# A change to a kernel

A Trainium2 kernel in Tile for eight cores. Each change is traced through the code before it is run; then its result is given, and at the end why.

## The inputs

From the reference program:

~~~python
D_MODEL = 1024
BATCH = 1
SEQ = 512
DEPTH = 1
HEAD_DIM = 64
D_MIX = D_MODEL
SWA_WIDTH = D_MIX // 2
MOBA_WIDTH = D_MIX - SWA_WIDTH
SWA_Q_HEADS = SWA_WIDTH // HEAD_DIM
SWA_KV_HEADS = 2
SWA_KV_WIDTH = SWA_KV_HEADS * HEAD_DIM
MOBA_HEADS = MOBA_WIDTH // HEAD_DIM
N_HEADS_TOTAL = SWA_Q_HEADS + MOBA_HEADS
WINDOW = 128
SWA_BLOCK = 128
MOBA_BLOCK = 256
MOBA_TOPK = 3
MOBA_QCHUNK = 32
NUM_BUCKETS = 32
MAX_DISTANCE = 1024
PLE_DIM = 256
RMS_EPS = 1e-6
IN_SPLITS = (SWA_WIDTH, SWA_KV_WIDTH, SWA_KV_WIDTH, SWA_WIDTH,
             MOBA_WIDTH, MOBA_WIDTH, MOBA_WIDTH, MOBA_WIDTH)
IN_COLS = sum(IN_SPLITS)
kernel_name = "hybrid_swa_sink_moba_t5bias_ple"
_drawn_inputs = setup_float32
def setup_float32(seed: int = 0) -> dict:
    key = jax.random.key(0)
    ks = jax.random.split(key, 12)
    f32 = jnp.float32
    return {
        "x": jax.random.normal(ks[0], (BATCH, SEQ, D_MODEL), f32),
        "p": jax.random.normal(ks[1], (DEPTH, BATCH, SEQ, PLE_DIM), f32),
        "norm_in": 1.0 + 0.02 * jax.random.normal(ks[2], (DEPTH, D_MODEL), f32),
        "w_in": jax.random.normal(ks[3], (DEPTH, D_MODEL, IN_COLS), f32) * D_MODEL ** -0.5,
        "sinks": 0.5 * jax.random.normal(ks[4], (DEPTH, SWA_Q_HEADS), f32),
        "rel_bias": 0.5 * jax.random.normal(ks[5], (NUM_BUCKETS, N_HEADS_TOTAL), f32),
        "w_out": jax.random.normal(ks[6], (DEPTH, D_MIX, D_MODEL), f32) * D_MIX ** -0.5,
        "ple_norm": 1.0 + 0.02 * jax.random.normal(ks[7], (DEPTH, D_MODEL), f32),
        "w_ple_gate": jax.random.normal(ks[8], (DEPTH, D_MODEL, D_MODEL), f32) * D_MODEL ** -0.5,
        "w_ple_proj": jax.random.normal(ks[9], (DEPTH, PLE_DIM, D_MODEL), f32) * (0.5 * PLE_DIM ** -0.5),
        "final_norm": 1.0 + 0.02 * jax.random.normal(ks[10], (D_MODEL,), f32),
    }
def setup_float32(seed=0):
    import zlib
    import numpy as np
    out = dict(_drawn_inputs(seed))
    spreads = {}
    factors = {'norm_in': 8.0,
     'sinks': 54.619,
     'ple_norm': 64.0,
     'final_norm': 8.539,
     'p': 7.411,
     'w_ple_gate': 8.0,
     'w_ple_proj': 7.444}
    for name, (base, spread) in spreads.items():
        noise = np.random.default_rng([zlib.crc32(name.encode()), seed]).standard_normal(out[name].shape)
        drawn = base * np.exp(spread * noise) if base else spread * noise
        out[name] = __import__('jax').numpy.asarray(drawn.astype(out[name].dtype))
    for name, factor in factors.items():
        out[name] = (out[name] * factor).astype(out[name].dtype)
    return out
def setup_inputs():
    return {k: jnp.asarray(v).astype(jnp.bfloat16) for k, v in setup_float32(0).items()}
~~~

## The kernel

This version passes the check below.

~~~python
import math
from contextlib import ExitStack
import numpy as np
import ml_dtypes
import concourse.bass as bass
import concourse.tile as tile
from concourse import mybir
from concourse.kernels.custom_comms.operand import get_peer_info
from concourse.libnrt import PhysicalAddress, logical_to_physical_core_id
F32 = mybir.dt.float32
BF = mybir.dt.bfloat16
F16 = mybir.dt.float16
F32R = mybir.dt.float32r
ALU = mybir.AluOpType
ACTF = mybir.ActivationFunctionType
AX = mybir.AxisListType
GROUPS = [list(range(8))]
NEG = -1.0e30
EPS = 1e-6
MS = 1.0 / 64.0
def input_shard_spec():
    return {}
def _bucket(d):
    n = max(int(d), 0)
    if n < 16:
        return n
    v = np.float32(np.log(np.float32(n) / np.float32(16))) / np.float32(math.log(1024 / 16)) * np.float32(16)
    return min(16 + int(v), 31)
def _onehots():
    oh = np.zeros((33, 1024), np.float32)
    for y in range(640):
        d = 511 - y
        if d >= 0:
            oh[_bucket(d), y] = 1.0
        else:
            oh[32, y] = NEG
    for y in range(384):
        d = 255 - y
        if 0 <= d < 128:
            oh[_bucket(d), 640 + y] = 1.0
        else:
            oh[32, 640 + y] = NEG
    return oh.astype(ml_dtypes.bfloat16)
def _consts():
    c = np.zeros((128, 256), np.float32)
    c[:, 0:128] = np.eye(128)
    c[:, 128:256] = np.eye(128)[::-1]
    return c.astype(ml_dtypes.bfloat16)
def kernel(tc, ins, outs):
    nc = tc.nc
    x = ins["x"][0]
    p = ins["p"][0][0]
    w_in = ins["w_in"][0]
    w_out = ins["w_out"][0]
    w_gate = ins["w_ple_gate"][0]
    w_proj = ins["w_ple_proj"][0]
    out = outs[0][0]
    oh_d = nc.inline_tensor(_onehots(), "bias_onehot")
    cst_d = nc.inline_tensor(_consts(), "const_mats")
    rv_d = nc.dram_tensor("rv_scratch", [1024], BF)
    engs = {mybir.EngineType.PE, mybir.EngineType.Activation, mybir.EngineType.DVE,
            mybir.EngineType.Pool, mybir.EngineType.SP}
    with (
        tc.sbuf_pool(name="sb", bufs=1) as sb,
        tc.sbuf_pool(name="att", bufs=2) as att,
        tc.psum_pool(name="ps", bufs=1) as ps,
        tc.manual_schedule(engines=engs),
        ExitStack() as stack,
    ):
        def bank(i, shape, dt, name):
            return ps.tile(shape, dt, name=name, tag="b%d" % i)
        def warm(b_, n_, w=512):
            w_ = bank(b_, [128, 512], F32, "wrm")
            for _ in range(n_):
                nc.tensor.matmul(w_[:, 0:w], zt[:, 0:128], zt[:, 0:w], start=True, stop=True)
        def hold(dma, after):
            tc.add_manual_dep(dma.ins, after.ins.name, mybir.DependencyInfo(mybir.DependencyClass.Sync, mybir.DependencyReason.DATA), reason="keep the DMA engines free for the exchange")
        tab = sb.tile([33, 16], BF, name="tab")
        nc.vector.memset(tab[:], 1.0)
        zt = sb.tile([128, 512], BF, name="zt")
        nc.vector.memset(zt[:], 0.0)
        tl = sb.tile([128, 1], F32, name="tl")
        nc.scalar.activation(tl[:], zt[:, 0:1], ACTF.Exp)
        nc.scalar.dma_start(out=tab[0:32, :], in_=ins["rel_bias"][:, :])
        oh = sb.tile([33, 1024], BF, name="oh")
        nc.scalar.dma_start(out=oh[:], in_=oh_d[:, :])
        gg = sb.tile([16, 128], BF, name="gg")
        nc.gpsimd.dma_start(out=gg[0:8, :], in_=ins["norm_in"][0].rearrange("(k p) -> k p", p=128))
        nc.gpsimd.dma_start(out=gg[8:16, :], in_=ins["ple_norm"][0].rearrange("(k p) -> k p", p=128))
        cst = sb.tile([128, 256], BF, name="cst")
        xs = sb.tile([128, 4, 1024], BF, name="xs")
        for t in range(4):
            nc.sync.dma_start(out=xs[:, t, :], in_=x[t * 128:(t + 1) * 128, :])
            if t == 0:
                nc.sync.dma_start(out=cst[:], in_=cst_d[:, :])
        pid = nc.sync.partition_id()
        warm(7, 6)
        ident = cst[:, 0:128]
        anti = cst[:, 128:256]
        pidg = nc.gpsimd.partition_id()
        tc2 = sb.tile([33, 2], BF, name="tc2")
        nc.gpsimd.tensor_copy(out=tc2[:].rearrange("p (s o) -> p s o", o=1),
                              in_=tab[:].rearrange("p (s h) -> p s h", s=2)[:, :, bass.ds(pidg, 1)])
        id32 = sb.tile([128, 128], F32, name="id32")
        nc.gpsimd.tensor_copy(out=id32[:], in_=ident)
        id16 = sb.tile([128, 128], F16, name="id16")
        nc.gpsimd.tensor_copy(out=id16[:], in_=ident)
        mhalf = sb.tile([128, 4], F32, name="mhalf")
        nc.gpsimd.memset(mhalf[:], -0.5)
        sel = sb.tile([4, 4, 128], F32R, name="sel")
        nc.gpsimd.tensor_copy(out=sel[:], in_=ident[0:4, 0:4].unsqueeze(2).broadcast_to([4, 4, 128]))
        idm = sb.tile([32, 32], BF, name="idm")
        nc.gpsimd.tensor_scalar(out=idm[:], in0=cst[0:32, 0:32], scalar1=MS, scalar2=None, op0=ALU.mult)
        sink = sb.tile([128, 8], BF, name="sink")
        nc.gpsimd.dma_start(out=sink[:], in_=ins["sinks"][0:1, :].broadcast_to([128, 8]))
        mA = [sb.tile([128, 8, 32], F16, name="mA%d" % c) for c in range(2)]
        ev = [sb.tile([128, 2, 1024], BF, name="ev%d" % c) for c in range(2)]
        cc = stack.enter_context(tc.collective(replica_groups=GROUPS, shared_outs=[t[:] for t in mA + ev], sems=7))
        W = sb.tile([128, 8, 8, 64], BF, name="W")
        SEG = [(0, 1), (1280, 1), (512, 4), (1792, 1), (768, 1), (2816, 1), (640, 4), (2304, 1)]
        def load_w(s):
            o, dv = SEG[s]
            h = pid if dv == 1 else pid // 4
            nc.sync.dma_start(
                out=W[:, :, s, :],
                in_=w_in[:, o:o + 512 // dv].rearrange("(k p) c -> p k c", p=128)[:, :, bass.ds(h * 64, 64)],
            )
        TB = sb.tile([128, 512], BF, name="TB")
        TS = sb.tile([128, 256], BF, name="TS")
        BB = sb.tile([128, 512], BF, name="BB")
        BS = sb.tile([128, 256], BF, name="BS")
        za = [sb.tile([128, 257], F32, name="za%d" % i) for i in range(2)]
        nsk = sb.tile([128, 1], F32, name="nsk")
        rvc = sb.tile([128, 8], F32, name="rvc")
        rv = sb.tile([8, 128], BF, name="rv")
        wo = sb.tile([128, 8, 1024], BF, name="wo")
        wg = sb.tile([128, 8, 1024], BF, name="wg")
        wp = sb.tile([128, 2, 1024], BF, name="wp")
        xm = sb.tile([32, 2, 1024], BF, name="xm")
        pm = sb.tile([32, 2, 256], BF, name="pm")
        fn = sb.tile([128, 256], BF, name="fn")
        xg = sb.tile([128, 8, 512], F16, name="xg")
        ss = sb.tile([128, 5], F32, name="ss")
        sqj = sb.tile([128, 1024], BF, name="sqj")
        sqj2 = sb.tile([128, 1024], BF, name="sqj2")
        rm = sb.tile([128, 4], F32, name="rm")
        r1 = sb.tile([128, 4], F32, name="r1")
        rh = sb.tile([128, 4], F32, name="rh")
        rT = sb.tile([4, 128], F32R, name="rT")
        rbc = sb.tile([128, 512], F32, name="rbc")
        gf = sb.tile([128, 16], F32, name="gf")
        xt = [bank(k, [128, 2, 512], BF, "xt%d" % k) for k in range(4)]
        def xpose(t, ks=range(8)):
            for k in ks:
                nc.tensor.transpose(xt[k // 2][:, k % 2, t * 128:(t + 1) * 128], xs[:, t, k * 128:(k + 1) * 128], ident)
        def sq_act(t, c0, c1, o):
            nc.scalar.activation(sqj[:, c0:c1], xs[:, t, c0:c1], ACTF.Square, accum_out=ss[:, o:o + 1])
        def sq_dve(t, c0, c1, o):
            nc.vector.scalar_tensor_tensor(
                out=sqj2[:, c0:c1], in0=xs[:, t, c0:c1], scalar=1.0, in1=xs[:, t, c0:c1],
                op0=ALU.mult, op1=ALU.mult, accum_out=ss[:, o:o + 1])
        xpose(0)
        sq_act(0, 0, 1024, 0)
        sq_dve(1, 0, 1024, 1)
        xpose(1)
        rvp = bank(6, [128, 8], F32, "rvp")
        for j in range(8):
            h = 1 if j < 5 else 0
            nc.tensor.matmul(rvp[:, j:j + 1], oh[:, j * 128:(j + 1) * 128], tc2[:, h:h + 1], start=(j == 0), stop=True, skip_group_check=True)
        gps = bank(4, [128, 16], BF, "gps")
        nc.tensor.transpose(gps[:], gg[:], ident[0:16, 0:16])
        nc.vector.tensor_copy(out=rvc[:], in_=rvp[:])
        nc.vector.tensor_copy(out=gf[:], in_=gps[:])
        xpose(2, range(0, 5))
        rvt = bank(5, [8, 128], F32, "rvt")
        nc.tensor.transpose(rvt[:], rvc[:], id32[:])
        nc.vector.tensor_copy(out=rv[:], in_=rvt[:])
        xpose(2, range(5, 8))
        sq_act(2, 0, 1024, 2)
        xpose(3)
        sq_dve(3, 0, 512, 3)
        sq_act(3, 512, 1024, 4)
        warm(7, 3)
        KO = [0, 2, 1, 3, 4, 6, 5, 7]
        for n_, k in enumerate(KO):
            src = xt[k // 2][:, k % 2, :]
            if k in (0, 1, 6):
                nc.scalar.activation(xg[:, k, :], src, ACTF.Copy, scale=gf[:, k:k + 1])
            else:
                nc.vector.tensor_scalar(out=xg[:, k, :], in0=src, scalar1=gf[:, k:k + 1], scalar2=None, op0=ALU.mult)
            if n_ == 1:
                nc.vector.tensor_tensor(out=ss[:, 3:4], in0=ss[:, 3:4], in1=ss[:, 4:5], op=ALU.add)
                nc.vector.tensor_scalar(out=rm[:], in0=ss[:, 0:4], scalar1=1.0 / 1024, scalar2=EPS, op0=ALU.mult, op1=ALU.add)
                nc.gpsimd.tensor_tensor(out=r1[:], in0=rm[:], in1=mhalf[:], op=ALU.pow)
                nc.gpsimd.tensor_scalar(out=nsk[:], in0=sink[:, bass.ds(pidg, 1)], scalar1=-1.0, scalar2=None, op0=ALU.mult)
                for i in range(2):
                    nc.gpsimd.tensor_copy(out=za[i][:, 256:257], in_=nsk[:])
        for s in range(5):
            load_w(s)
        nc.sync.dma_start(out=rv_d[:].rearrange("(a b) -> a b", a=8), in_=rv[:])
        for s in range(5, 6):
            load_w(s)
        rva = rv_d[:]
        nc.sync.dma_start(out=TB[:], in_=bass.AP(rva.tensor, 0, [[1, 128], [1, 512]]))
        nc.sync.dma_start(out=TS[:], in_=bass.AP(rva.tensor, 640, [[1, 128], [1, 256]]))
        for s in range(6, 8):
            load_w(s)
        big = []
        for k in range(0, 8, 2):
            for h in range(2):
                big.append(nc.sync.dma_start(
                    out=wo[h * 64:(h + 1) * 64, k:k + 2],
                    in_=w_out[h * 512 + k * 64:h * 512 + (k + 2) * 64, :].rearrange("(s p) n -> p s n", p=64),
                ))
        for k in range(8):
            big.append(nc.sync.dma_start(out=wg[:, k, :], in_=w_gate[k * 128:(k + 1) * 128, :]))
        for k in range(2):
            big.append(nc.sync.dma_start(out=wp[:, k, :], in_=w_proj[k * 128:(k + 1) * 128, :]))
        for n in range(4, len(big)):
            hold(big[n], big[n - 4])
        qT = sb.tile([128, 512], F16, name="qT")
        kT = sb.tile([128, 512], F16, name="kT")
        qps = bank(4, [128, 512], F32, "qps")
        kps = [bank(5, [128, 256], F32, "kps0"), bank(7, [128, 256], F32, "kps1")]
        for k in KO:
            nc.tensor.matmul(qps[:], W[:, k, 0:2, :].rearrange("p a b -> p (a b)"), xg[:, k, :], start=(k == KO[0]), stop=(k == KO[-1]))
            if k == KO[-2]:
                rtp = bank(6, [4, 128], F32, "rtp")
                nc.tensor.transpose(rtp[:], r1[:], id32[:])
        nc.vector.tensor_copy(out=rT[:], in_=rtp[:])
        rbp = bank(0, [128, 512], F32, "rbp")
        for c in range(2):
            for k in KO:
                nc.tensor.matmul(kps[c][:], W[:, k, 2:4, :].rearrange("p a b -> p (a b)"), xg[:, k, c * 256:(c + 1) * 256], start=(k == KO[0]), stop=(k == KO[-1]))
                if c == 0 and k == KO[3]:
                    for t in range(4):
                        nc.tensor.matmul(rbp[:, t * 128:(t + 1) * 128], sel[:, t, :], rT[:], start=True, stop=True)
                if c == 1 and k == KO[3]:
                    bsp = bank(6, [128, 256], F32, "bsp")
                    nc.tensor.matmul(bsp[:], anti, TS[:], start=True, stop=True)
                    bbp = bank(1, [128, 512], F32, "bbp")
                    nc.tensor.matmul(bbp[:], anti, TB[:], start=True, stop=True)
        nc.scalar.copy(rbc[:], rbp[:])
        nc.scalar.activation(BS[:], bsp[:], ACTF.Copy, scale=-1.0)
        nc.scalar.activation(BB[:], bbp[:], ACTF.Copy, scale=-1.0)
        nc.vector.tensor_scalar(out=rh[:], in0=r1[:], scalar1=0.5 * MS, scalar2=None, op0=ALU.mult)
        f1 = sb.tile([128, 32], F32, name="f1")
        fold = sb.tile([128, 4, 32], F32, name="fold")
        nc.vector.tensor_reduce(f1[:], ident.rearrange("p (b m) -> p m b", m=32), axis=AX.X, op=ALU.add)
        nc.gpsimd.dma_start(out=xm[:], in_=x.rearrange("(c n) f -> n c f", c=2)[bass.ds(pidg * 32, 32)])
        nc.gpsimd.dma_start(out=pm[:], in_=p.rearrange("(c n) f -> n c f", c=2)[bass.ds(pidg * 32, 32)])
        for q in range(4):
            nc.gpsimd.dma_start(
                out=fn[q * 32:(q + 1) * 32, :],
                in_=ins["final_norm"][q * 256:(q + 1) * 256].unsqueeze(0).broadcast_to([32, 256]),
            )
        nc.gpsimd.tensor_copy(out=fold[:], in_=f1[:].unsqueeze(1).broadcast_to([128, 4, 32]))
        def evac_q(c):
            cs = slice(c * 256, (c + 1) * 256)
            nc.vector.scalar_tensor_tensor(out=qT[:, cs], in0=qps[:, cs], scalar=-0.125, in1=rbc[:, cs], op0=ALU.mult, op1=ALU.mult)
        def evac_k(c):
            cs = slice(c * 256, (c + 1) * 256)
            nc.vector.tensor_tensor(out=kT[:, cs], in0=kps[c][:], in1=rbc[:, cs], op=ALU.mult)
        v = sb.tile([128, 4, 128], F16, name="v")
        g = sb.tile([128, 4, 128], F32, name="g")
        th = sb.tile([128, 4, 128], F32, name="th")
        sg = sb.tile([128, 4, 128], F32, name="sg")
        vgp = {}
        def proj(c, s, tl_=(0, 1)):
            if 0 in tl_:
                vgp[c, s] = bank(s // 2 - 2, [128, 2, 128], F32, "vg%d%d" % (c, s))
            for t in tl_:
                for k in range(8):
                    nc.tensor.matmul(
                        vgp[c, s][:, t, :], xg[:, k, (2 * c + t) * 128:(2 * c + t + 1) * 128],
                        W[:, k, s:s + 2, :].rearrange("p a b -> p (a b)"),
                        start=(k == 0 and t == 0), stop=(k == 7), skip_group_check=True,
                    )
        def half(c):
            return slice(2 * c, 2 * c + 2)
        def v_evac(c):
            nc.vector.tensor_tensor(out=v[:, half(c)], in0=vgp[c, 6][:], in1=rh[:, half(c)].unsqueeze(2).broadcast_to([128, 2, 128]), op=ALU.mult)
        def g_evac(c):
            nc.vector.tensor_tensor(out=g[:, half(c)], in0=vgp[c, 4][:], in1=r1[:, half(c)].unsqueeze(2).broadcast_to([128, 2, 128]), op=ALU.mult)
        def g_tanh(c):
            nc.scalar.activation(th[:, half(c)], g[:, half(c)], ACTF.Tanh, scale=0.5)
        def g_silu(c):
            nc.vector.scalar_tensor_tensor(out=sg[:, half(c)], in0=th[:, half(c)], scalar=1.0, in1=g[:, half(c)], op0=ALU.add, op1=ALU.mult)
        mixT = [sb.tile([128, 256], F16, name="mixT%d" % c) for c in range(2)]
        st = {}
        def lo_(i):
            return 0 if i else 128
        def scores(i):
            n = 128 * (i + 1)
            lo = lo_(i)
            Sa = bank(2 + 2 * (i % 2), [128, 256], F32, "Sa%d" % i)
            Sb = bank(3 + 2 * (i % 2), [128, 512], F32, "Sb%d" % i)
            nc.tensor.matmul(Sa[:, lo:256], qT[0:64, i * 128:(i + 1) * 128], kT[0:64, 128 * (i - 1) + lo:128 * (i + 1)], start=True, stop=True)
            nc.tensor.matmul(Sb[:, 0:n], qT[64:128, i * 128:(i + 1) * 128], kT[64:128, 0:n], start=True, stop=True)
            st[i] = dict(Sa=Sa, Sb=Sb)
            st[i]["nm"] = att.tile([128, 2], F32, name="nm")
            st[i]["sums"] = att.tile([128, 2], F32, name="sums")
        def max_a(i):
            lo = lo_(i)
            nc.vector.tensor_tensor_reduce(out=za[i % 2][:, lo:256], in0=st[i]["Sa"][:, lo:256], in1=BS[:, lo:256],
                                           scale=1.0, scalar=nsk[:], op0=ALU.add, op1=ALU.min, accum_out=st[i]["nm"][:, 0:1])
        def max_b(i):
            n = 128 * (i + 1)
            st[i]["zb"] = att.tile([128, 512], F32, name="zb")
            nc.vector.tensor_tensor_reduce(out=st[i]["zb"][:, 0:n], in0=st[i]["Sb"][:, 0:n], in1=BB[:, 512 - n:512],
                                           scale=1.0, scalar=3.0e38, op0=ALU.add, op1=ALU.min, accum_out=st[i]["nm"][:, 1:2])
        def exp_a(i):
            d, lo = st[i], lo_(i)
            d["Pa"] = att.tile([128, 257], F16, name="Pa")
            nc.scalar.activation(d["Pa"][:, lo:257], za[i % 2][:, lo:257], ACTF.Exp, bias=d["nm"][:, 0:1], scale=-1.0, accum_out=d["sums"][:, 0:1])
        def exp_b(i):
            d, n = st[i], 128 * (i + 1)
            d["Pb"] = att.tile([128, 512], F16, name="Pb")
            nc.scalar.activation(d["Pb"][:, 0:n], d["zb"][:, 0:n], ACTF.Exp, bias=d["nm"][:, 1:2], scale=-1.0, accum_out=d["sums"][:, 1:2])
        def ptrans(i):
            d = st[i]
            j0 = 0 if i else 1
            PT = bank(6 + i % 2, [128, 6, 128], F16, "PT%d" % i)
            d["PT"] = PT
            if i == 3:
                d["PT2"] = bank(0, [128, 3, 128], F16, "PTx")
            for j in range(j0, 2):
                nc.tensor.transpose(PT[:, j, :], d["Pa"][:, j * 128:(j + 1) * 128], id16[:])
            for j in range(i + 1):
                o = d["PT2"][:, j - 1, :] if i == 3 and j > 0 else PT[:, 2 + j, :]
                nc.tensor.transpose(o, d["Pb"][:, j * 128:(j + 1) * 128], id16[:])
        def pt_copy(i, act=False):
            d = st[i]
            j0, PT = (0 if i else 1), d["PT"]
            d["PTs"] = att.tile([128, 6, 128], F16, name="PTs")
            if i == 3:
                nc.scalar.copy(d["PTs"][:, 0:3, :], PT[:, 0:3, :])
                nc.vector.tensor_copy(out=d["PTs"][:, 3:6, :], in_=d["PT2"][:])
            elif act:
                nc.scalar.copy(d["PTs"][:, j0:3 + i, :], PT[:, j0:3 + i, :])
            else:
                nc.vector.tensor_copy(out=d["PTs"][:, j0:3 + i, :], in_=PT[:, j0:3 + i, :])
        def recip(i):
            d = st[i]
            d["rs"] = att.tile([128, 2], F32, name="rs")
            nc.vector.reciprocal(out=d["rs"][:], in_=d["sums"][:])
        def scale_gate(i):
            c = i // 2
            if i % 2 == 0:
                st["sgr", c] = att.tile([128, 4, 64], F32, name="sgr")
            h = 2 * (i % 2)
            nc.gpsimd.tensor_tensor(
                out=st["sgr", c][:, h:h + 2, :], in0=sg[:, i, :].rearrange("p (s d) -> p s d", s=2),
                in1=st[i]["rs"][:].unsqueeze(2).broadcast_to([128, 2, 64]), op=ALU.mult)
        def pv(i):
            d, c = st[i], i // 2
            PTs = d["PTs"]
            j0 = 0 if i else 1
            if i % 2 == 0:
                st["O", c] = bank(6, [128, 4, 64], F32, "O%d" % c)
            O = st["O", c]
            h = 2 * (i % 2)
            for j in range(j0, 2):
                nc.tensor.matmul(O[:, h, :], PTs[:, j, :], v[:, i - 1 + j, 0:64], start=(j == j0), stop=(j == 1), skip_group_check=True)
            for j in range(i + 1):
                nc.tensor.matmul(O[:, h + 1, :], PTs[:, 2 + j, :], v[:, j, 64:128], start=(j == 0), stop=(j == i), skip_group_check=True)
        def mix_(c):
            st["mix", c] = att.tile([128, 256], F16, name="mix")
            nc.vector.tensor_tensor(out=st["mix", c][:].rearrange("p (s d) -> p s d", s=4), in0=st["O", c][:], in1=st["sgr", c][:], op=ALU.mult)
        def mtrans(c):
            mT = bank(7, [128, 256], F16, "mT%d" % c)
            for i in range(2):
                nc.tensor.transpose(mT[:, i * 128:(i + 1) * 128], st["mix", c][:, i * 128:(i + 1) * 128], id16[:])
            st["last", c] = nc.vector.tensor_copy(out=mixT[c][:], in_=mT[:])
        yb = [sb.tile([128, 256], BF, name="yb%d" % c) for c in range(2)]
        pmT = sb.tile([128, 2, 2, 32], BF, name="pmT")
        s2 = {}
        def ple_t():
            pT2 = bank(2, [128, 2, 2, 32], BF, "pT2")
            for c in range(2):
                for k in range(2):
                    nc.tensor.transpose(pT2[:, c, k, :], pm[:, c, k * 128:(k + 1) * 128], ident[0:32, 0:32])
            nc.vector.tensor_copy(out=pmT[:], in_=pT2[:])
        def ple_mm(c):
            s2["pp", c] = bank(2 + c, [128, 256], F32, "pp%d" % c)
            for k in range(2):
                for q in range(4):
                    nc.tensor.matmul(s2["pp", c][q * 32:(q + 1) * 32, :], pmT[:, c, k, :], wp[:, k, q * 256:(q + 1) * 256],
                                     start=(k == 0), stop=(k == 1))
        def out_mm(c):
            px = bank(4 + c, [128, 256], F32, "px%d" % c)
            for q in range(4):
                nc.tensor.matmul(px[q * 32:(q + 1) * 32, :], idm[:], xm[:, c, q * 256:(q + 1) * 256], start=True, stop=False)
            for s in range(8):
                for q in range(4):
                    nc.tensor.matmul(px[q * 32:(q + 1) * 32, :], mA[c][:, s, :], wo[:, s, q * 256:(q + 1) * 256], start=False, stop=(s == 7))
            s2[c] = dict(px=px)
        def out_ev(c):
            px = s2[c]["px"]
            x1h = att.tile([128, 256], F16, name="x1h")
            nc.vector.tensor_copy(out=x1h[:], in_=px[:])
            sq2 = att.tile([128, 2], F32, name="sq2")
            junk = att.tile([128, 256], BF, name="junk")
            nc.scalar.activation(junk[:], x1h[:], ACTF.Square, accum_out=sq2[:, 0:1])
            s2[c].update(sq2=sq2, junk=junk, x1h=x1h)
        def norm_t(c):
            d = s2[c]
            x1p = bank(3, [128, 2, 128], F16, "x1p%d" % c)
            for j in range(2):
                nc.tensor.transpose(x1p[:, j, :], d["x1h"][:, j * 128:(j + 1) * 128], id16[:])
            d["x1T"] = att.tile([128, 2, 4, 32], F16, name="x1T")
            g2v = gf[:, 8:16].rearrange("p (q j) -> p j q", j=2).unsqueeze(3).broadcast_to([128, 2, 4, 32])
            nc.vector.tensor_tensor(out=d["x1T"][:], in0=x1p[:].rearrange("p j (q r) -> p j q r", q=4), in1=g2v, op=ALU.mult)
        def norm_r(c):
            d = s2[c]
            fp = bank(c, [128, 1], F32, "fpa%d" % c)
            nc.tensor.matmul(fp[:], fold[:].rearrange("p a b -> p (a b)"), d["sq2"][:, 0:1], start=True, stop=True)
            rm2 = att.tile([128, 1], F32, name="rm2")
            nc.vector.tensor_scalar(out=rm2[:], in0=fp[:], scalar1=4.0 / 1024, scalar2=EPS / 1024, op0=ALU.mult, op1=ALU.add)
            d["r2"] = att.tile([128, 1], F32, name="r2")
            nc.gpsimd.tensor_tensor(out=d["r2"][:], in0=rm2[:], in1=mhalf[:, 0:1], op=ALU.pow)
        def gate(c, ks):
            d = s2[c]
            if ks[0] == 0:
                d["pg"] = bank(6 + c, [128, 256], F32, "pg%d" % c)
            for k in ks:
                for q in range(4):
                    nc.tensor.matmul(d["pg"][q * 32:(q + 1) * 32, :], d["x1T"][:, k % 2, k // 2, :], wg[:, k, q * 256:(q + 1) * 256], start=(k == 0), stop=(k == 7))
        def gate_tanh(c):
            d = s2[c]
            d["tg"] = att.tile([128, 256], F32, name="tg")
            nc.scalar.activation(d["tg"][:], d["pg"][:], ACTF.Tanh, scale=d["r2"][:])
        def fin_u(c):
            d = s2[c]
            d["u"] = att.tile([128, 256], F32, name="u")
            nc.vector.scalar_tensor_tensor(out=d["u"][:], in0=d["tg"][:], scalar=1.0, in1=s2["pp", c][:], op0=ALU.add, op1=ALU.mult)
        def fin_y(c):
            d = s2[c]
            d["y"] = att.tile([128, 256], F32, name="y")
            nc.vector.scalar_tensor_tensor(out=d["y"][:], in0=d["u"][:], scalar=0.5 * MS, in1=d["px"][:], op0=ALU.mult, op1=ALU.add)
            nc.scalar.activation(d["junk"][:], d["y"][:], ACTF.Square, accum_out=d["sq2"][:, 1:2])
        def fin_f(c, eng):
            d = s2[c]
            d["yf"] = att.tile([128, 256], F32, name="yf")
            eng.tensor_tensor(out=d["yf"][:], in0=d["y"][:], in1=fn[:], op=ALU.mult)
        def fin_r(c):
            d = s2[c]
            fq = bank(c, [128, 1], F32, "fpb%d" % c)
            nc.tensor.matmul(fq[:], fold[:].rearrange("p a b -> p (a b)"), d["sq2"][:, 1:2], start=True, stop=True)
            rm3 = att.tile([128, 1], F32, name="rm3")
            nc.vector.tensor_scalar(out=rm3[:], in0=fq[:], scalar1=4.0 / 4096, scalar2=EPS / 4096, op0=ALU.mult, op1=ALU.add)
            d["r3"] = att.tile([128, 1], F32, name="r3")
            nc.gpsimd.tensor_tensor(out=d["r3"][:], in0=rm3[:], in1=mhalf[:, 0:1], op=ALU.pow)
        def fin_o(c):
            d = s2[c]
            nc.vector.tensor_scalar(out=yb[c][:], in0=d["yf"][:], scalar1=d["r3"][:], scalar2=None, op0=ALU.mult)
        def place(arm, r):
            lg = arm.logical - arm.logical % 8 + r
            return PhysicalAddress.from_phys(logical_to_physical_core_id(lg, arm.node_id_4), node_id=arm.node_id_4)
        def link(arm, r):
            return get_peer_info(place(arm, r), place(arm, 0))
        def to_root(arm, cc, c):
            r = arm.logical % 8
            to = link(arm, r)
            sem = cc.sems[2 + 2 * c + r // 4].sem
            row = r % 4 * 32
            cc.remote_dma_fused([bass.RemoteDMATransfer(dma_engine_mask=to.peer_dma_mask, pieces=[
                ([bass.Src(yb[c][q * 32:(q + 1) * 32, :])],
                 [bass.Dst(ev[c][row:row + 32, r // 4, q * 256:(q + 1) * 256], rid=to.peer_routing_id, pnc=to.peer_pid, write_sem=sem)])
                for q in range(4)])], local_sem=cc.sems[6])
        def engines(arm, r):
            return bin(link(arm, r).peer_dma_mask).count("1")
        ov = out.rearrange("(c h r) f -> c h r f", c=2, h=2)
        evac_q(0)
        evac_q(1)
        evac_k(0)
        scores(0)
        max_a(0)
        max_b(0)
        exp_a(0)
        exp_b(0)
        scores(1)
        max_a(1)
        max_b(1)
        exp_a(1)
        exp_b(1)
        evac_k(1)
        proj(0, 4)
        g_evac(0)
        g_tanh(0)
        proj(0, 6, (0,))
        ptrans(0)
        pt_copy(0)
        g_silu(0)
        recip(0)
        scale_gate(0)
        proj(0, 6, (1,))
        ptrans(1)
        pt_copy(1, act=True)
        recip(1)
        scale_gate(1)
        v_evac(0)
        scores(2)
        max_a(2)
        exp_a(2)
        max_b(2)
        exp_b(2)
        pv(0)
        pv(1)
        mix_(0)
        scores(3)
        max_a(3)
        exp_a(3)
        max_b(3)
        exp_b(3)
        ptrans(2)
        recip(2)
        proj(1, 4)
        g_evac(1)
        g_tanh(1)
        mtrans(0)
        cc.remote_dma_broadcast_einops(mA[0][:], mixT[0][:], remote_sem=cc.sems[0], rearrange="R p (S t) -> S p R t")
        pt_copy(2)
        g_silu(1)
        recip(3)
        scale_gate(2)
        scale_gate(3)
        proj(1, 6)
        ptrans(3)
        v_evac(1)
        pt_copy(3)
        warm(2, 1)
        pv(2)
        pv(3)
        mix_(1)
        mtrans(1)
        cc.remote_dma_broadcast_einops(mA[1][:], mixT[1][:], remote_sem=cc.sems[1], rearrange="R p (S t) -> S p R t")
        ple_t()
        cc.wait_inc(cc.sems[0], 16, acquire=[mA[0][:]])
        out_mm(0)
        out_ev(0)
        warm(0, 2)
        norm_t(0)
        cc.wait_inc(cc.sems[1], 16, acquire=[mA[1][:]])
        out_mm(1)
        out_ev(1)
        norm_r(0)
        gate(0, range(3))
        norm_t(1)
        gate(0, range(3, 8))
        gate_tanh(0)
        norm_r(1)
        gate(1, range(4))
        ple_mm(0)
        gate(1, range(4, 8))
        gate_tanh(1)
        ple_mm(1)
        fin_u(0)
        fin_y(0)
        fin_u(1)
        fin_y(1)
        fin_f(0, nc.gpsimd)
        fin_r(0)
        fin_f(1, nc.vector)
        fin_o(0)
        for arm in tc.SwitchCoreId([mybir.EngineType.Pool], n=256):
            to_root(arm, cc, 0)
        fin_r(1)
        fin_o(1)
        for arm in tc.SwitchCoreId([mybir.EngineType.Pool, mybir.EngineType.SP, mybir.EngineType.Activation], n=256):
            to_root(arm, cc, 1)
            if arm.logical % 8 == 0:
                for c in range(2):
                    for h in range(2):
                        cc.wait_inc(cc.sems[2 + 2 * c + h], sum(engines(arm, h * 4 + r) for r in range(4)), acquire=[ev[c][:, h, :]])
                        (nc.sync, nc.scalar)[h].dma_start(out=ov[c][h], in_=ev[c][:, h, :])
            cc.wait_inc(cc.sems[6], 2 * engines(arm, arm.logical % 8), acquire_for_writing=[yb[0][:], yb[1][:]], block_collective=True)
~~~

## The check

Each version is built for the chip and then run in the instruction-level simulator with its race detector on. The run must end, and the outputs must be finite and agree with the reference within bounds. A version can fail by a data race, a semaphore race, a deadlock, NaN or inf, wrong values, a read of memory that it has not written, or a refusal by the build. The simulator fills memory that was never written with NaN and refuses most reads of bytes that still belong to an earlier tile. Tile gives a tile its slot at its first write; tiles of one tag take their slots in the order in which the code first writes them, while other ready work may be reordered; a deadlock over slots is found when the kernel is built.

## Change 1, to the kernel above

~~~diff
--- before.py
+++ after.py
@@ -146,6 +146,7 @@
         rm = sb.tile([128, 4], F32, name="rm")
         r1 = sb.tile([128, 4], F32, name="r1")
         rh = sb.tile([128, 4], F32, name="rh")
+        rg = sb.tile([128, 4], F32, name="rg")
         rT = sb.tile([4, 128], F32R, name="rT")
         rbc = sb.tile([128, 512], F32, name="rbc")
         gf = sb.tile([128, 16], F32, name="gf")
@@ -175,6 +176,7 @@
         rvt = bank(5, [8, 128], F32, "rvt")
         nc.tensor.transpose(rvt[:], rvc[:], id32[:])
         nc.vector.tensor_copy(out=rv[:], in_=rvt[:])
+        nc.gpsimd.dma_start(out=rv_d[:].rearrange("(a b) -> a b", a=8), in_=rv[:])
         xpose(2, range(5, 8))
         sq_act(2, 0, 1024, 2)
         xpose(3)
@@ -197,13 +199,10 @@
                     nc.gpsimd.tensor_copy(out=za[i][:, 256:257], in_=nsk[:])
         for s in range(5):
             load_w(s)
-        nc.sync.dma_start(out=rv_d[:].rearrange("(a b) -> a b", a=8), in_=rv[:])
-        for s in range(5, 6):
-            load_w(s)
         rva = rv_d[:]
         nc.sync.dma_start(out=TB[:], in_=bass.AP(rva.tensor, 0, [[1, 128], [1, 512]]))
         nc.sync.dma_start(out=TS[:], in_=bass.AP(rva.tensor, 640, [[1, 128], [1, 256]]))
-        for s in range(6, 8):
+        for s in range(5, 8):
             load_w(s)
         big = []
         for k in range(0, 8, 2):
@@ -216,8 +215,8 @@
             big.append(nc.sync.dma_start(out=wg[:, k, :], in_=w_gate[k * 128:(k + 1) * 128, :]))
         for k in range(2):
             big.append(nc.sync.dma_start(out=wp[:, k, :], in_=w_proj[k * 128:(k + 1) * 128, :]))
-        for n in range(4, len(big)):
-            hold(big[n], big[n - 4])
+        for n in range(3, len(big)):
+            hold(big[n], big[n - 3])
         qT = sb.tile([128, 512], F16, name="qT")
         kT = sb.tile([128, 512], F16, name="kT")
         qps = bank(4, [128, 512], F32, "qps")
@@ -244,6 +243,7 @@
         nc.scalar.activation(BS[:], bsp[:], ACTF.Copy, scale=-1.0)
         nc.scalar.activation(BB[:], bbp[:], ACTF.Copy, scale=-1.0)
         nc.vector.tensor_scalar(out=rh[:], in0=r1[:], scalar1=0.5 * MS, scalar2=None, op0=ALU.mult)
+        nc.vector.tensor_scalar(out=rg[:], in0=r1[:], scalar1=0.5, scalar2=None, op0=ALU.mult)
         f1 = sb.tile([128, 32], F32, name="f1")
         fold = sb.tile([128, 4, 32], F32, name="fold")
         nc.vector.tensor_reduce(f1[:], ident.rearrange("p (b m) -> p m b", m=32), axis=AX.X, op=ALU.add)
@@ -262,7 +262,6 @@
             cs = slice(c * 256, (c + 1) * 256)
             nc.vector.tensor_tensor(out=kT[:, cs], in0=kps[c][:], in1=rbc[:, cs], op=ALU.mult)
         v = sb.tile([128, 4, 128], F16, name="v")
-        g = sb.tile([128, 4, 128], F32, name="g")
         th = sb.tile([128, 4, 128], F32, name="th")
         sg = sb.tile([128, 4, 128], F32, name="sg")
         vgp = {}
@@ -280,12 +279,11 @@
             return slice(2 * c, 2 * c + 2)
         def v_evac(c):
             nc.vector.tensor_tensor(out=v[:, half(c)], in0=vgp[c, 6][:], in1=rh[:, half(c)].unsqueeze(2).broadcast_to([128, 2, 128]), op=ALU.mult)
-        def g_evac(c):
-            nc.vector.tensor_tensor(out=g[:, half(c)], in0=vgp[c, 4][:], in1=r1[:, half(c)].unsqueeze(2).broadcast_to([128, 2, 128]), op=ALU.mult)
         def g_tanh(c):
-            nc.scalar.activation(th[:, half(c)], g[:, half(c)], ACTF.Tanh, scale=0.5)
+            for t in range(2):
+                nc.scalar.activation(th[:, 2 * c + t], vgp[c, 4][:, t, :], ACTF.Tanh, scale=rg[:, 2 * c + t:2 * c + t + 1])
         def g_silu(c):
-            nc.vector.scalar_tensor_tensor(out=sg[:, half(c)], in0=th[:, half(c)], scalar=1.0, in1=g[:, half(c)], op0=ALU.add, op1=ALU.mult)
+            nc.vector.scalar_tensor_tensor(out=sg[:, half(c)], in0=th[:, half(c)], scalar=1.0, in1=vgp[c, 4][:], op0=ALU.add, op1=ALU.mult)
         mixT = [sb.tile([128, 256], F16, name="mixT%d" % c) for c in range(2)]
         st = {}
         def lo_(i):
@@ -320,10 +318,10 @@
         def ptrans(i):
             d = st[i]
             j0 = 0 if i else 1
-            PT = bank(6 + i % 2, [128, 6, 128], F16, "PT%d" % i)
+            PT = bank((6, 7, 7, 2)[i], [128, 6, 128], F16, "PT%d" % i)
             d["PT"] = PT
             if i == 3:
-                d["PT2"] = bank(0, [128, 3, 128], F16, "PTx")
+                d["PT2"] = bank(3, [128, 3, 128], F16, "PTx")
             for j in range(j0, 2):
                 nc.tensor.transpose(PT[:, j, :], d["Pa"][:, j * 128:(j + 1) * 128], id16[:])
             for j in range(i + 1):
@@ -349,15 +347,17 @@
             if i % 2 == 0:
                 st["sgr", c] = att.tile([128, 4, 64], F32, name="sgr")
             h = 2 * (i % 2)
+            st[i]["rq"] = att.tile([128, 2], F32, name="rq")
+            nc.gpsimd.tensor_tensor(out=st[i]["rq"][:], in0=st[i]["rs"][:], in1=r1[:, i:i + 1].broadcast_to([128, 2]), op=ALU.mult)
             nc.gpsimd.tensor_tensor(
                 out=st["sgr", c][:, h:h + 2, :], in0=sg[:, i, :].rearrange("p (s d) -> p s d", s=2),
-                in1=st[i]["rs"][:].unsqueeze(2).broadcast_to([128, 2, 64]), op=ALU.mult)
+                in1=st[i]["rq"][:].unsqueeze(2).broadcast_to([128, 2, 64]), op=ALU.mult)
         def pv(i):
             d, c = st[i], i // 2
             PTs = d["PTs"]
             j0 = 0 if i else 1
             if i % 2 == 0:
-                st["O", c] = bank(6, [128, 4, 64], F32, "O%d" % c)
+                st["O", c] = bank(6 + c, [128, 4, 64], F32, "O%d" % c)
             O = st["O", c]
             h = 2 * (i % 2)
             for j in range(j0, 2):
@@ -368,7 +368,7 @@
             st["mix", c] = att.tile([128, 256], F16, name="mix")
             nc.vector.tensor_tensor(out=st["mix", c][:].rearrange("p (s d) -> p s d", s=4), in0=st["O", c][:], in1=st["sgr", c][:], op=ALU.mult)
         def mtrans(c):
-            mT = bank(7, [128, 256], F16, "mT%d" % c)
+            mT = bank(6, [128, 256], F16, "mT%d" % c)
             for i in range(2):
                 nc.tensor.transpose(mT[:, i * 128:(i + 1) * 128], st["mix", c][:, i * 128:(i + 1) * 128], id16[:])
             st["last", c] = nc.vector.tensor_copy(out=mixT[c][:], in_=mT[:])
@@ -472,64 +472,57 @@
             return bin(link(arm, r).peer_dma_mask).count("1")
         ov = out.rearrange("(c h r) f -> c h r f", c=2, h=2)
         evac_q(0)
-        evac_q(1)
         evac_k(0)
         scores(0)
-        max_a(0)
-        max_b(0)
-        exp_a(0)
-        exp_b(0)
         scores(1)
-        max_a(1)
-        max_b(1)
-        exp_a(1)
-        exp_b(1)
+        for i in range(2):
+            max_a(i)
+            exp_a(i)
+            max_b(i)
+            exp_b(i)
+        evac_q(1)
         evac_k(1)
         proj(0, 4)
-        g_evac(0)
         g_tanh(0)
-        proj(0, 6, (0,))
+        proj(0, 6)
         ptrans(0)
         pt_copy(0)
-        g_silu(0)
-        recip(0)
-        scale_gate(0)
-        proj(0, 6, (1,))
+        scores(2)
         ptrans(1)
         pt_copy(1, act=True)
-        recip(1)
-        scale_gate(1)
-        v_evac(0)
-        scores(2)
         max_a(2)
         exp_a(2)
+        scores(3)
+        v_evac(0)
         max_b(2)
         exp_b(2)
-        pv(0)
-        pv(1)
-        mix_(0)
-        scores(3)
+        recip(0)
+        recip(1)
+        g_silu(0)
+        scale_gate(0)
+        scale_gate(1)
         max_a(3)
         exp_a(3)
         max_b(3)
         exp_b(3)
+        proj(1, 4)
+        pv(0)
+        pv(1)
+        mix_(0)
+        proj(1, 6)
         ptrans(2)
         recip(2)
-        proj(1, 4)
-        g_evac(1)
         g_tanh(1)
         mtrans(0)
         cc.remote_dma_broadcast_einops(mA[0][:], mixT[0][:], remote_sem=cc.sems[0], rearrange="R p (S t) -> S p R t")
+        v_evac(1)
         pt_copy(2)
         g_silu(1)
         recip(3)
         scale_gate(2)
         scale_gate(3)
-        proj(1, 6)
         ptrans(3)
-        v_evac(1)
         pt_copy(3)
-        warm(2, 1)
         pv(2)
         pv(3)
         mix_(1)
~~~

### Trace

1. The diff, hunk by hunk.
- `rg` added: SBUF, [128, 4] F32.
- The `rv` store to `rv_d` moves from `nc.sync` to `nc.gpsimd`, and is written earlier.
- The old store and the separate `load_w(5)` go; the TB and TS reads now stand before `load_w(5..7)`.
- `hold` distance 4 becomes 3.
- `rg = 0.5 * r1` on VectorE.
- `g` and `g_evac` go; `g_tanh` reads `vgp[c, 4]` (bank 0) with a pointer scale; `g_silu` reads `vgp[c, 4]` too.
- `ptrans` banks become (6, 7, 7, 2); `PTx` goes to bank 3.
- New `rq` [128, 2] in pool `att`; `scale_gate` multiplies by it.
- `O` goes to bank 6 + c; `mT` goes to bank 6.
- The call order is rewritten: `evac_q(1)` now follows the softmax of tiles 0 and 1, scores are issued earlier, the projections move and `warm(2, 1)` is gone.

2. The `rv` store. `nc.gpsimd.dma_start(out=rv_d[:]...)` follows the VectorE write `nc.vector.tensor_copy(out=rv[:], in_=rvt[:])`. TB and TS read `rv_d` through `bass.AP(rva.tensor, ...)`. Is store before load ordered? The Trainium skill's DMA page says that two DMAs are not ordered even on one queue, so the earlier sync-to-sync form also needed a semaphore. Both accesses name the same DRAM tensor, with the store traced before the loads, and Tile generates the semaphore from its access history. Moving the issuing engine does not take away a wait that the queue was giving. The reads cover 0 to 638 and 640 to 1022, all inside the 1024 written elements.

3. The sync queue and `hold`. The TB load can stall `load_w(5)` to `load_w(7)` until the gpsimd store completes. The store needs only `rv`, from `rvt`, `rvc` and `rvp`, none of which needs W. No cycle there. `hold(big[n], big[n - 3])` for n = 3..17 points each DMA to an earlier one; the list has 8 + 8 + 2 = 18 entries. No cycle.

4. The gate operands. `th[:, 2*c+t]` is [128, 128], `vgp[c, 4][:, t, :]` is [128, 128] F32 in PSUM, and the scale `rg[:, 2*c+t:2*c+t+1]` is [128, 1] F32 in SBUF. ScalarE may read PSUM and take a pointer scale. `rg` is written by VectorE before any `g_tanh`. `g_silu` has one PSUM input, `vgp[c, 4][:]`, and one SBUF input, `th`, which is within the one-PSUM-input limit for VectorE. `rq` on GpSimd uses only `rs` and `r1`, both SBUF.

5. The gate arithmetic. Old: `sg = (tanh(g/2) + 1) * g` with g = r1 * raw, times 1/sum. New: `th = tanh(0.5 * r1 * raw)`, `sg = (th + 1) * raw`, and `rq = rs * r1[:, i]`. The factor r1 has moved from `sg` to `rq`; sequence tile i is column i of r1. Same value.

6. Banks, walked by tag (bufs=1). A tile's slot is freed only after every accessor of the earlier tile.
- b0: xt0, rbp, vg04 (last read `g_silu(0)`), vg14 (last read `g_silu(1)`), then `warm(0, 2)`. `proj(1, 4)` stands after `g_silu(0)`. Closes.
- b1: bbp, vg06 (read by `v_evac(0)`), vg16 after it. Closes.
- b2: Sa0, Sa2 (read by `max_a(2)`), PT3, pT2. b3: Sb0, Sb2 (`max_b(2)`), PTx, x1p and pp in later order. Close.
- b6: bsp, PT0 (`pt_copy(0)`), O0 (`mix_(0)`), mT0, mT1. Closes.
- b7: kps1 (`evac_k(1)`), PT1, PT2 after `pt_copy(1)`, O1 after `pt_copy(2)`. Closes.
- b5: kps0 (`evac_k(0)`), then Sb1 in `scores(1)`, written after it. Closes.
- b4 remains: gps, qps, Sa1, Sa3, px0. Step 7 takes it.

7. Bank 4 at `scores(1)`. `qps = bank(4, [128, 512], F32, "qps")` is read by two instructions: `evac_q(0)` on columns 0:256 and `evac_q(1)` on columns 256:512. `Sa1` is `bank(2 + 2 * (i % 2), ...)` with i = 1, so tag b4. Its first write is the matmul `Sa[:, 0:256]` in `scores(1)`.
The new order is `evac_q(0)`, `evac_k(0)`, `scores(0)`, `scores(1)`, the loop over i = 0, 1, then `evac_q(1)`. When Sa1 is first written, one reader of `qps` is still to come. Does that reader get a chance to run?
VectorE, in written order: `max_a(0)`, `max_b(0)`, `max_a(1)`, `max_b(1)`, `evac_q(1)`. `max_a(1)` reads `st[1]["Sa"]`, which is Sa1. So the Sa1 matmul waits for the release of qps, the release waits for `evac_q(1)`, `evac_q(1)` stands behind `max_a(1)` on VectorE, and `max_a(1)` waits for the Sa1 matmul. That is a closed cycle.

8. Can VectorE run `evac_q(1)` earlier? It reads qps and rbc and writes `qT[:, 256:512]`, so no data of tiles 0 or 1 holds it. Only its place in the queue does. All five engines are listed in `tc.manual_schedule(engines=engs)`, which by its name fixes each engine's order as written, and the Trainium skill's PSUM page gives VectorE's queue as strict FIFO. Nothing printed moves `evac_q(1)` forward. The old text had `evac_q(1)` before `scores(0)`, so qps was fully read before Sa1 existed.
Columns do not rescue it: Sa1 is a different tile on the same tag with one slot, so it cannot share the bank with the live half of qps.

9. `att` pool, two slots. Is there a second cycle? `exp_a(2)` first writes sums of tile 2, which needs sums of tile 0 freed by `recip(0)`, now written after `exp_a(2)`. On VectorE the instructions between are `max_a(2)`, `v_evac(0)` and `max_b(2)`. `max_b(2)` needs Sb2, the zb slot of tile 0 (read by `exp_b(0)`) and nm. None waits for `exp_a(2)`, so `recip(0)` is reached. `exp_a(3)` likewise follows `recip(1)`. Pa and Pb of tile 2 need `ptrans(0)`, of tile 3 `ptrans(1)`, both earlier. PTs of tile 2 needs `pv(0)`, earlier. No cycle.

10. Remaining reads. `scores(0)` reads qT columns 0:128 and kT 0:128, and `scores(1)` reads qT 128:256 and kT 0:256, all written by `evac_q(0)` and `evac_k(0)`. `scores(2)` and `scores(3)` follow `evac_q(1)` and `evac_k(1)`. `pv(1)` reads v tiles 0 and 1 after `v_evac(0)`, and `pv(3)` follows `v_evac(1)`. No unwritten bytes.

11. Weighing. The operands are legal, the arithmetic is unchanged and the other banks hand over cleanly. The one fault is the b4 cycle among `scores(1)`, `max_a(1)` and `evac_q(1)`. It does not depend on timing once engine order is as written, and slot cycles are found at the build, before any simulated access. The remaining doubt is only whether the scheduler might hoist `evac_q(1)`. The forecast is a deadlock over the slot of bank 4.

Verdict before the run: it deadlocks (chance of passing: 6 in 100).

### Result

The version deadlocked.

~~~text
concourse.bass_interp.DeadlockException: Deadlock detected!
Tile Sa1_359 (needed by I-361, InstMatmult from kernel.py::296) is waiting for a slot of tag 'b4' of pool 'ps' (bufs=1); all of that tag's slots are held by qps_289.
If the tiles on a line above must be live at the same time, raise bufs= for their tag or give some of them another tag.
Core 0, ins I-362, InstMatmult from kernel.py::297 deadlocked waiting for instruction I-361, InstMatmult from kernel.py::296 to start in instruction I-362
Core 0, ins I-372, InstCustomDveAnt from kernel.py::303 deadlocked waiting for instruction I-361, InstMatmult from kernel.py::296 to complete in instruction I-372
Core 0, ins I-374, InstActivation from kernel.py::313 deadlocked waiting for instruction I-372, InstCustomDveAnt from kernel.py::303 to complete in instruction I-374
Core 0, ins I-376, InstCustomDveAnt from kernel.py::308 deadlocked waiting for instruction I-362, InstMatmult from kernel.py::297 to complete in instruction I-376
Core 0, ins I-376, InstCustomDveAnt from kernel.py::308 deadlocked waiting for instruction I-372, InstCustomDveAnt from kernel.py::303 to start in instruction I-376
Core 0, ins I-378, InstActivation from kernel.py::317 deadlocked waiting for instruction I-376, InstCustomDveAnt from kernel.py::308 to complete in instruction I-378
Core 0, ins I-378, InstActivation from kernel.py::317 deadlocked waiting for instruction I-374, InstActivation from kernel.py::313 to start in instruction I-378
Core 0, ins I-379, InstTensorScalarPtr from kernel.py::260 deadlocked waiting for instruction I-376, InstCustomDveAnt from kernel.py::308 to start in instruction I-379
Core 0, ins I-380, InstTensorTensor from kernel.py::263 deadlocked waiting for instruction I-379, InstTensorScalarPtr from kernel.py::260 to start in instruction I-380
Core 0, ins I-382, InstMatmult from kernel.py::273 deadlocked waiting for i
~~~

## Trying a fix

Step 7 found this cycle: Sa1_359, needed by I-361, waits for b4 held by qps_289; I-372 is `max_a(1)` and I-379 is `evac_q(1)`, queued behind it. The last `qps` read must precede `max_a(1)`, so only `evac_q(1)` moves; the grouped softmax and `evac_k(1)` stay.

~~~diff
--- before.py
+++ after.py
@@ -475,4 +475,5 @@
         evac_k(0)
         scores(0)
+        evac_q(1)
         scores(1)
         for i in range(2):
@@ -481,5 +482,4 @@
             max_b(i)
             exp_b(i)
-        evac_q(1)
         evac_k(1)
         proj(0, 4)
~~~

VectorE now finishes both reads of `qps` before any softmax, so b4 can pass to Sa1. Nothing is added to SBUF or PSUM. The remaining risk is a hidden fault at `exp_a(2)`, whose sums slot waits for the later `recip(0)`; the VectorE work before that, `v_evac(0)` and `max_b(2)`, needs disjoint bytes or finished inputs, so it should proceed. The other tags hand over in order. A pass is likely. Chance of passing: 88 in 100.

The patched version passed the check.

The pass confirms that `evac_q(1)` ahead of `scores(1)` lets the run end with agreeing outputs, in the simulator only and not on a chip. The patch cures the fault. It gives up part of the change: `max_a(0)` and `max_b(0)` now wait behind `evac_q(1)` on VectorE. "must precede `max_a(1)`" holds while `qps` and `Sa1` share `b4`. A place after `max_b(0)` and before `max_a(1)` would also break the cycle by the code, untested.

## Why change 1 failed

The deciding rule is that a one-slot tag is freed only after every accessor of the earlier tile, while VectorE keeps the written order. The slot half and the "to start" waits come from the message, the order of calls from the code. In the starting kernel `evac_q(1)` stood before `scores(0)`, so both reads of `qps` preceded every instruction that needed `Sa1`.

On a chip. The build stops while the instructions are being ordered, so no program exists and nothing reaches a chip.

The trace in hindsight. The forecast was right, and by the real cause. Step 7 decided it; that I-379, which is `evac_q(1)`, is the last read that `qps` waits for comes from the code.

Step 9 has one false list: "On VectorE the instructions between are `max_a(2)`, `v_evac(0)` and `max_b(2)`". `max_a(2)` precedes `exp_a(2)`; between `exp_a(2)` and `recip(0)` stand only `v_evac(0)` and `max_b(2)`. Its finding of no cycle is unaffected.

Step 8 took the fixed order partly from the name `tc.manual_schedule`. The "to start" waits of I-376 and I-379 settle that doubt.

The clean results of steps 2, 5, 6, 9 and 10 concern code that the patched version keeps, apart from the place of `evac_q(1)`, and its pass agrees with them.

To carry over. When a kernel with a fixed engine order has a use of a tile moved later, or the first write of the next tile of its tag moved earlier, check each one-slot tag: no use of the old tile may wait, through its place on its engine or through other instructions, for the first write of the next tile.
